# A change to a kernel

A Trainium2 kernel in raw Bass for eight cores. Each change is traced through the code before it is run; then its result is given, and at the end why.

## The inputs

From the reference program:

~~~python
D_MODEL = 1024
BATCH = 8
SEQ = 4096
DEPTH = 1
N_HEADS = 8
HEAD_DIM = 64
D_ATTN = N_HEADS * HEAD_DIM
BLOCK = 256
TOPK = 3
Q_CHUNK = 32
NUM_BUCKETS = 32
MAX_DISTANCE = 128
D_RNN = D_MODEL
RNN_BLOCKS = 16
RNN_BLOCK_DIM = D_RNN // RNN_BLOCKS
CONV_WIDTH = 4
LRU_C = 8.0
D_FF = 4 * D_MODEL
EPS = 1e-6
IN_SPLITS = (D_ATTN, D_ATTN, D_ATTN, D_RNN, D_RNN, D_MODEL, D_MODEL)
D_IN = sum(IN_SPLITS)
kernel_name = "hybrid_moba_rglru_gated_block"
def setup_inputs(seed: int = 0) -> dict:
    key = jax.random.key(seed)
    ks = jax.random.split(key, 20)
    L, D = DEPTH, D_MODEL
    nrm = lambda k, shape, s: jax.random.normal(k, shape, jnp.float32) * s
    u = jax.random.uniform(ks[13], (L, D_RNN), jnp.float32, minval=0.9, maxval=0.999)
    sa = u ** (1.0 / LRU_C)
    lam = jnp.log(sa) - jnp.log1p(-sa)
    return {
        "x": nrm(ks[0], (BATCH, SEQ, D), 1.0),
        "norm1_w": 1.0 + nrm(ks[1], (L, D), 0.02),
        "w_in": nrm(ks[2], (L, D, D_IN), D ** -0.5),
        "b_gate": nrm(ks[3], (L, 2, D), 0.1),
        "q_norm_w": 1.0 + nrm(ks[4], (L, HEAD_DIM), 0.02),
        "k_norm_w": 1.0 + nrm(ks[5], (L, HEAD_DIM), 0.02),
        "rel_bias": nrm(ks[6], (NUM_BUCKETS, N_HEADS), 0.2),
        "conv_w": nrm(ks[7], (L, CONV_WIDTH, D_RNN), CONV_WIDTH ** -0.5),
        "conv_b": nrm(ks[8], (L, D_RNN), 0.02),
        "w_rg_a": nrm(ks[9], (L, RNN_BLOCKS, RNN_BLOCK_DIM, RNN_BLOCK_DIM), RNN_BLOCK_DIM ** -0.5),
        "b_rg_a": nrm(ks[10], (L, D_RNN), 0.1),
        "w_rg_i": nrm(ks[11], (L, RNN_BLOCKS, RNN_BLOCK_DIM, RNN_BLOCK_DIM), RNN_BLOCK_DIM ** -0.5),
        "b_rg_i": nrm(ks[12], (L, D_RNN), 0.1),
        "lru_lambda": lam,
        "w_proj_attn": nrm(ks[14], (L, D_ATTN, D), D_ATTN ** -0.5),
        "w_proj_rnn": nrm(ks[15], (L, D_RNN, D), D_RNN ** -0.5),
        "w_out": nrm(ks[16], (L, D, D), D ** -0.5),
        "norm2_w": 1.0 + nrm(ks[17], (L, D), 0.02),
        "w_ff1": nrm(ks[18], (L, D, D_FF), D ** -0.5),
        "w_ff2": nrm(ks[19], (L, D_FF, D), D_FF ** -0.5),
    }
~~~

## The kernel

This version passes the check below. Parts that the changes do not touch are left out, as marked.

~~~python
import math
import heapq
import contextlib
import numpy as np
import ml_dtypes
import concourse.bass as bass
import concourse.mybir as mybir
from concourse.bass_utils import run_bass_kernel_spmd
F32 = mybir.dt.float32
BF16 = mybir.dt.bfloat16
AF = mybir.ActivationFunctionType
ALU = mybir.AluOpType
AX = mybir.AxisListType
S, D, NH, DH = 4096, 1024, 8, 64
DFF = 4096
NT, CH, NCH, TPC = 32, 512, 8, 4
NB = 16
EPS = 1e-6
NEG = -30000.0
NCORES = 8
class Op:
    __slots__ = ("eng", "fn", "reads", "writes", "dsem", "cost", "lat", "nbytes", "fam", "prio", "nowaw", "tag", "extra")
class Prog:
    ENGS = ("sync", "scalar", "vector", "gpsimd", "tensor")
    HOP = 120.0
    HOPT = 350.0
    FAMS = {"exp": (0,), "tanh": (0, 1), "gelu": (1,), "sqrt": (2,), "ln": (3,), "expln": (3,)}
    def __init__(self):
        self.ops = []
        self.regions = {}
        self.serial = 0
        self.bias = 0.0
        self.latest = {}
    def region(self, name, lo, hi):
        self.serial += 1
        self.regions[name] = (lo, hi, self.serial)
    def add(self, eng, fn, reads=(), writes=(), dsem=None, cost=100.0, lat=0.0, nbytes=0, fam=None, nowaw=False, tag="", extra=()):
        o = Op()
        o.extra = extra
        o.eng, o.fn, o.reads, o.writes, o.dsem = eng, fn, tuple(reads), tuple(writes), dsem
        o.cost, o.lat, o.nbytes, o.fam, o.nowaw, o.tag = cost, lat, nbytes, fam, nowaw, tag
        o.prio = len(self.ops) + self.bias
        self.ops.append(o)
        for k in o.writes:
            self.latest[k] = len(self.ops) - 1
        return len(self.ops) - 1
    def after(self, *keys):
        return tuple(self.latest[k] for k in keys)
# ... lines 49 to 198 left out
    WGAP = 700.0
# ... lines 200 to 241 left out
    def emit(self, nc, final_keys, filler=None):
# ... lines 243 to 249 left out
        def skip(j, i):
            return ops[j].eng == "tensor" and ops[i].eng == "tensor"
# ... lines 252 to 306 left out
        sems = {s: stack.enter_context(nc.semaphore(s.replace(":", "_"))) for s in names}
# ... lines 308 to 311 left out
        def run(ename, h):
            for i in order[ename]:
                for s, v in waits[i]:
                    h.wait_ge(sems[s], v)
                ins = ops[i].fn(h)
                if sig[i] is not None:
                    ins.then_inc(sems[sig[i][0]], 16 if ops[i].dsem is not None else 1)
            if ename == "sync":
                for s, v in fw.items():
                    h.wait_ge(sems[s], v)
# ... lines 322 to 324 left out
                def _(e):
                    run("sync", e)
                @block.scalar
                def _(e):
                    run("scalar", e)
                @block.vector
                def _(e):
                    run("vector", e)
                @block.gpsimd
                def _(e):
                    run("gpsimd", e)
                @block.tensor
                def _(e):
                    run("tensor", e)
def _t5_bucket(n):
    n = np.maximum(n, 0)
    nf = np.maximum(n, 1).astype(np.float32)
    large = 16 + (np.log(nf / np.float32(16)) / np.float32(math.log(8.0)) * np.float32(16)).astype(np.int32)
    large = np.minimum(large, 31)
    return np.where(n < 16, n, large)
def _host_consts():
    c = {}
    c["c_identb"] = np.eye(128, dtype=np.float32).astype(ml_dtypes.bfloat16)
    G = np.zeros((33, 384), np.float32)
# ... lines 349 to 357 left out
    E = np.zeros((16, S), np.float32)
# ... lines 359 to 376 left out
def build_nc():
    nc = bass.Bass("TRN2", target_bir_lowering=False)
    def dt_in(name, shape, dt=F32):
        return nc.dram_tensor(name, list(shape), dt, kind="ExternalInput").ap()
    def scr(name, shape, dt):
        return nc.dram_tensor(name, list(shape), dt, kind="Internal").ap()
# ... lines 383 to 393 left out
    qk_d = dt_in("qk_col", [128, 2])
    relb_d = dt_in("rel_bias", [32, NH])
    pvec_d = dt_in("pvec", [128, 8 * 11])
    cid_d = dt_in("c_identb", [128, 128], BF16)
# ... lines 398 to 401 left out
    outT_d = nc.dram_tensor("outT", [D, S], F32, kind="ExternalOutput").ap()
    scr_w = scr("scr_w", [NH, 384], F32)
    bt_s = scr("bt_s", [128, NH * 256], BF16)
    VW = 288
    q_s = scr("q_s", [NCH, 2, 128, 4, 256], BF16)
    k_s = scr("k_s", [NB, 128, 4, 256], BF16)
    v_s = scr("v_s", [128, NCH, NH, VW], BF16)
    t1_s = scr("t1_s", [NCH, 8, 128, 512], F32)
    rm_s = scr("rm_s", [NCH, 8, 128, 512], F32)
# ... lines 411 to 415 left out
    P = Prog()
# ... lines 417 to 419 left out
    peak = [0]
    def fsize(ap):
        n_ = 1
        for d_ in ap.shape[1:]:
            n_ *= d_
        return n_
    def alloc(name, shape, dtype):
        h = st[-1].enter_context(nc.sbuf_tensor("s_" + name, [128] + list(shape), dtype, align_bytes=64))
        esz = 4 if dtype == F32 else 2
        n_ = esz
        for s_ in shape:
            n_ *= s_
        lo = (cur[0] + 63) // 64 * 64
        cur[0] = lo + n_
        peak[0] = max(peak[0], cur[0])
        P.region(name, lo, lo + n_)
        full = (slice(None),) * (len(shape) + 1)
        return h[full]
    with root:
        banks = [root.enter_context(nc.psum_tensor("bank%d" % i, [128, 512], F32)) for i in range(8)]
        bankf = [b[:, :] for b in banks]
        bankb = [b[:, :].bitcast(BF16) for b in banks]
        def op(eng, meth, reads, writes, tag="", cost=None, **kw):
            lat = 0.0
            fam = None
            if eng == "tensor":
                nmov = fsize(kw["rhs"]) if "rhs" in kw else 128
                c_ = max(nmov / 2.4 + 2.6, 28.0)
                if "rhs" in kw and kw["rhs"].dtype == F32:
                    c_ *= 4
                lat = 170.0
            else:
                ref = kw.get("out", kw.get("ap", kw.get("in_")))
                nel = fsize(ref)
                src = kw.get("in_", kw.get("in0", None))
                ps = any(r[0] == "B" and len(r) == 2 for r in reads)
                if eng == "scalar":
                    nel = max(nel, fsize(src))
                    c_ = (nel + (172 if ps else 224)) / 1.2 + 10.0
                    for p_ in ("scale", "bias"):
                        if p_ in kw and not isinstance(kw[p_], (int, float)):
                            c_ += 90.0
                    lat = 90.0
                elif eng == "vector":
                    if meth == "tensor_reduce":
                        nel = fsize(src)
                    r_ = 1.0
                    if meth in ("tensor_copy", "tensor_scalar", "memset"):
                        if src is not None and src.dtype == BF16 and ref.dtype == BF16:
                            r_ = 0.5
                        elif not ps:
                            r_ = 0.5
                    if meth == "tensor_tensor_scan":
                        r_ = 2.1
                    if meth == "reciprocal":
                        r_ = 6.0
                    c_ = nel * r_ / 0.96 + (150.0 if ps else 130.0)
                    if meth == "scalar_tensor_tensor":
                        c_ += 50.0
                else:
                    c_ = nel * (1.8 if meth == "tensor_tensor" else 1.4) + 150.0
                    if kw.get("op", None) == ALU.pow:
                        c_ = nel * 170.0 + 400.0
                if eng == "scalar" and "func" in kw:
                    fam = {AF.Exp: "exp", AF.Tanh: "tanh", AF.Ln: "ln", AF.Sqrt: "sqrt", AF.Gelu_apprx_tanh: "gelu"}.get(kw["func"])
                    fam = kw.pop("fam", fam)
            if cost is not None:
                c_ = cost
            return P.add(eng, lambda e, m=meth, kw=kw: getattr(e, m)(**kw), reads, writes, cost=c_, lat=lat, fam=fam, tag=tag or (writes[0] if writes else ""))
        def dma(q, out, in_, dsem, reads, writes, nowaw=False, extra=()):
            esz = 4 if in_.dtype == F32 else 2
            nb = esz * in_.shape[0] * fsize(in_)
            return P.add(q, lambda e: e.dma_start(out=out, in_=in_), reads, writes, dsem=dsem,
                         cost=(1000.0 if q == "gpsimd" else 80.0), nbytes=nb, nowaw=nowaw, tag="dma:" + dsem, extra=extra)
        identb = alloc("identb", [128], BF16)
        pvec = alloc("pvec", [8, 11], F32)
        nwc = alloc("nwc", [8], F32)
        nsp = alloc("nsp", [8], F32)
        hbias = alloc("hbias", [8, 4], F32)
        tmp8 = alloc("tmp8", [8], F32)
        qkcol = alloc("qkcol", [2], F32)
        qkw = alloc("qkw", [1], F32)
        kmBD = alloc("kmBD", [4, 2, 16], BF16)
        mtab = alloc("mtab", [3, 16, 16], F32)
        onesf = alloc("onesf", [128], F32)
        BT = alloc("BT", [NH, 256], BF16)
        base2 = cur[0]
        st.append(contextlib.ExitStack())
        wx = [alloc("wx%d" % p, [8, 256], BF16) for p in range(4)]
        wy = [alloc("wy%d" % p, [8, 256], BF16) for p in range(4)]
        wbda = alloc("wbda", [8, 128], BF16)
        wbdi = alloc("wbdi", [8, 128], BF16)
        hstate = alloc("hstate", [16], F32)[:, 0:8]
        NR = 4
        xr = [alloc("xr%d" % i, [CH + 3], F32) for i in range(8)]
        endX = cur[0]
        st.append(contextlib.ExitStack())
        qc0 = alloc("qc0", [4, CH], BF16)
        kc0 = alloc("kc0", [4, CH], BF16)
        vc0 = alloc("vc0", [NH, VW], BF16)
        NPA = 4
        PTa = [alloc("PTa%d" % i, [CH], BF16) for i in range(NPA)]
        otma = alloc("otma", [4, 512], BF16)
        oTa = alloc("oTa", [4, CH], BF16)
        rcpa = alloc("rcpa", [4], F32)
        tabx = alloc("tabx", [NH], F32)
        Gs = alloc("Gs", [384], F32)
        wrow = alloc("wrow", [384], F32)
        Js = alloc("Js", [128], BF16)
        hk2 = alloc("hk2", [NH, 256], BF16)
        endA0 = cur[0]
        st.pop().close()
        cur[0] = endX
        RNAMES = (("cv", CH, F32), ("cvb", CH, BF16), ("rr", CH, F32), ("ii", CH, F32), ("aa", CH, F32), ("gq", CH, F32))
        cv, cvb, rr, ii, aa, gq = [[alloc("%s%d" % (nm, i), [n_], d_) for i in range(NR)] for nm, n_, d_ in RNAMES]
        endR = cur[0]
        assert endA0 <= endR
        NHB = 3
        hTb = [None] * 3
        for i in range(2):
            hTb[i] = alloc("hTb%d" % i, [TPC, 8, 128], BF16)
        NORN = 16
# ... lines 542 to 544 left out
        NXS, NHT = 4, 6
# ... lines 546 to 553 left out
        kst = [alloc("kstr%d" % i, [4, 256], BF16) for i in range(2)]
        vst = alloc("vst", [NH, VW], BF16)
        stat = alloc("stat", [4], F32)
        mhalf = alloc("mhalf", [16], F32)
# ... lines 558 to 560 left out
        hT = [alloc("hT%d" % i, [8, 128], BF16) for i in range(NHT)]
        pA_peak = cur[0]
        orn, wga, wgr, wpr = [], [], [], []
        tok_tiles = x_d.rearrange("(n p) d -> n p d", p=128)
        def load_x(t, extra=()):
            dma("sync", xs[t % NXS], tok_tiles[t], "x%d" % (t % NXS), [], ["xs%d" % (t % NXS)], extra=extra)
        dma("sync", identb, cid_d, "c0a", [], ["identb"])
        load_x(0)
        dma("sync", nw, nw_d, "c0b", [], ["nw"])
        for j in range(3):
            dma("gpsimd", wqkv[j], wqkv_d[j].rearrange("p (a b) -> p a b", a=8), "wqkv%d" % j, [], ["wqkv%d" % j], extra=P.after("xs%d" % j) if j else ())
            if j == 0:
                for t in range(1, NXS):
                    load_x(t)
        op("vector", "memset", [], ["mhalf"], ap=mhalf, constant=-0.5)
        dma("sync", qkcol, qk_d, "c0e", [], ["qkcol"])
        op("vector", "scalar_tensor_tensor", ["qkcol"], ["qkw"], out=qkw, in0=qkcol[:, 0:1], scalar=DH ** -0.5,
           in1=qkcol[:, 1:2], op0=ALU.mult, op1=ALU.mult)
        op("vector", "memset", [], ["kmBD"], ap=kmBD.rearrange("p a b c -> p (a b c)"), constant=0.0)
        op("vector", "memset", [], ["onesf"], ap=onesf, constant=1.0)
        op("vector", "memset", [], ["hstate"], ap=hstate, constant=0.0)
        for v_, vk in ((vc0, "vc0"), (vst, "vst")):
            op("gpsimd", "memset", [], [vk], ap=v_.rearrange("p a b -> p (a b)"), constant=1.0)
        def bias_table(late):
            op("vector", "memset", [], ["tabx"], ap=tabx[32:33, :], constant=NEG)
            dma("sync", tabx[0:32, :], relb_d, "c1a", [], ["tabx"], extra=late)
            dma("sync", Gs[0:33, :], cG_d, "c1b", [], ["Gs"], extra=late)
            dma("sync", Js, cJ_d, "c1c", [], ["Js"], extra=late)
        def bias_table1():
            b = tbank()
            op("tensor", "matmul", ["tabx", "Gs"], ["B%d" % b], out=bankf[b][0:8, 0:384], lhsT=tabx[0:33, :], rhs=Gs[0:33, :], start=True, stop=True)
            op("vector", "tensor_copy", ["B%d" % b], ["wrow"], out=wrow[0:8, :], in_=bankf[b][0:8, 0:384])
            dma("sync", scr_w, wrow[0:8, :], "c2", ["wrow"], ["scr_w"])
            dma("gpsimd", hk2, bass.AP(scr_w.tensor, 0, [[1, 128], [384, NH], [1, 256]]), "c3", ["scr_w"], ["hk2"])
        def bias_table2(g):
            b = rbank()
            op("tensor", "matmul", ["hk2", "Js"], ["B%d" % b], out=bankf[b], lhsT=Js, rhs=hk2[:, 2 * g:2 * g + 2, :].rearrange("p a b -> p (a b)"), start=True, stop=True)
            op("vector", "tensor_copy", ["B%d" % b], ["BT"], out=BT[:, 2 * g:2 * g + 2, :], in_=bankf[b].rearrange("p (a b) -> p a b", a=2, b=256))
        def ring(banks_):
            box = [0]
            def take():
                b = banks_[box[0] % len(banks_)]
                box[0] += 1
                return b
            return take
# ... lines 606 to 609 left out
        def FEn(t):
# ... lines 611 to 615 left out
            op("scalar", "activation", ["xs%d" % s], ["junk", "stat:%d" % sl], out=junk, in_=xs[s], func=AF.Square, scale=D ** -0.5, accum_out=stat[:, sl:sl + 1])
            op("gpsimd", "tensor_scalar", ["stat:%d" % sl], ["stat:%d" % sl], out=stat[:, sl:sl + 1], in0=stat[:, sl:sl + 1], scalar1=EPS, scalar2=None, op0=ALU.add)
            op("gpsimd", "tensor_tensor", ["stat:%d" % sl, "mhalf"], ["rstd:%d" % sl], out=rstd[:, sl:sl + 1], in0=stat[:, sl:sl + 1], in1=mhalf[:, 0:1], op=ALU.pow)
            op("vector", "scalar_tensor_tensor", ["xs%d" % s, "rstd:%d" % sl, "nw"], ["hb%d" % hi], out=hb[hi], in0=xs[s], scalar=rstd[:, sl:sl + 1],
               in1=nw, op0=ALU.mult, op1=ALU.mult)
# ... lines 621 to 628 left out
        def FEmm(t, j):
            hk = "hT%d" % (t % NHT)
            h_ = hT[t % NHT]
            b = abank()
            for dt_ in range(8):
                op("tensor", "matmul", [hk, "wqkv%d" % j], ["B%d" % b], tag="qkv", out=bankf[b], lhsT=h_[:, dt_, :],
                   rhs=wqkv[j][:, dt_, :], start=(dt_ == 0), stop=(dt_ == 7))
            return b
        def FEv(t):
            c, tl = t // TPC, t % TPC
            v_, vk = (vc0, "vc0") if c == 0 else (vst, "vst")
            b = FEmm(t, 2)
            op("scalar", "copy", ["B%d" % b], [vk], out=v_[:, :, 0:260].rearrange("p h (t e) -> p h t e", t=4)[:, :, tl, 0:64],
               in_=bankf[b].rearrange("p (a b) -> p a b", a=8, b=64))
            if tl == TPC - 1:
                dma("sync", v_s[:, c], v_, vk, [vk], ["v_s%d" % c])
        def FEp(t, j):
# ... lines 646 to 649 left out
            dst, dk = ((qa[s], "qa%d" % s), (ktm[s], "ktm%d" % s))[j]
            b = FEmm(t, j)
            op("scalar", "activation", ["B%d" % b], ["sq%d" % j], out=sq[j], in_=bankf[b], func=AF.Square, scale=DH ** -0.5)
            op("vector", "tensor_reduce", ["sq%d" % j], [sk], out=ss_, in_=sq[j].rearrange("p (a b) -> p a b", a=8, b=64), axis=AX.X, op=ALU.add)
            op("gpsimd", "tensor_scalar", [sk], [sk], out=ss_, in0=ss_, scalar1=EPS, scalar2=None, op0=ALU.add)
            op("gpsimd", "tensor_tensor", [sk, "mhalf"], [sk], out=ss_, in0=ss_, in1=mhalf[:, 0:8], op=ALU.pow)
            op("vector", "tensor_tensor", ["B%d" % b, sk], [dk], out=dst.rearrange("p (a b) -> p a b", a=8, b=64),
               in0=bankf[b].rearrange("p (a b) -> p a b", a=8, b=64), in1=ss_.unsqueeze(2).to_broadcast([128, 8, 64]), op=ALU.mult)
            g = (t // 2) % 2
            o_ = (t % 2) * 128
            nb_ = t // 2
            b = tbank()
            for hp in range(4):
                op("tensor", "transpose", [dk, "identb"], ["B%d" % b], out=bankb[b][:, hp * 128:(hp + 1) * 128], in_=dst[:, hp * 128:(hp + 1) * 128], identity=identb)
            src = bankb[b][:, 0:512].rearrange("p (a b) -> p a b", a=4, b=128)
            if c == 0:
                qk_, kk_, o_ = "qc0:%d" % t, "kc0:%d" % t, t * 128
                q_, k_ = qc0, kc0
            else:
                qk_, kk_ = "qstr%d" % g, "kstr%d" % g
                q_, k_ = qst[g], kst[g]
            if j == 0:
                op("vector", "tensor_copy", ["B%d" % b], [qk_], out=q_[:, :, o_:o_ + 128], in_=src)
                if t % 2 == 1 and c > 0:
                    dma("sync", q_s[c, nb_ % 2], q_, qk_, [qk_], ["q_s%d_%d" % (c, nb_ % 2)])
                return
            op("scalar", "activation", ["B%d" % b, "qkw"], [kk_], out=k_[:, :, o_:o_ + 128], in_=src, func=AF.Identity, scale=qkw)
            if t % 2 == 1:
                kks = [kk_] if c > 0 else ["kc0:%d" % (t - 1), kk_]
                k_ = k_ if c > 0 else kc0[:, :, (t - 1) * 128:(t + 1) * 128]
                dma("sync", k_s[nb_], k_, "kst%d" % g, kks, ["k_s%d" % nb_])
                if nb_ < NB - 1:
                    op("vector", "tensor_reduce", kks, ["kms"], out=kms, in_=k_, axis=AX.X, op=ALU.add)
                    for h2 in range(2):
                        op("vector", "tensor_scalar", ["kms"], ["kmBD:%d" % nb_], out=kmBD[h2 * 64:(h2 + 1) * 64, :, h2, nb_], in0=kms[h2 * 64:(h2 + 1) * 64, :],
                           scalar1=1.0 / 256, scalar2=None, op0=ALU.mult)
        def attention0():
            units = []
            n = [0]
            def unit(h, kt):
                def f():
                    hp, r0 = h // 2, (h % 2) * 64
                    q0 = kt * 128
                    nq = CH - q0
                    nb_ = min(256, nq)
                    pi = n[0] % NPA
                    n[0] += 1
                    op("tensor", "matmul", ["kc0:%d" % kt] + ["qc0:%d" % i for i in range(kt, 4)], ["B6"], tag="S0", out=bankf[6][:, 0:nq],
                       lhsT=kc0[r0:r0 + 64, hp, q0:q0 + 128], rhs=qc0[r0:r0 + 64, hp, q0:CH], start=True, stop=True)
                    op("vector", "tensor_tensor", ["B6", "BT"], ["B6"], tag="bias0", out=bankf[6][:, 0:nb_], in0=bankf[6][:, 0:nb_], in1=BT[:, h, 0:nb_], op=ALU.add)
                    op("scalar", "activation", ["B6"], ["PTa%d" % pi], out=PTa[pi][:, 0:nq], in_=bankf[6][:, 0:nq], func=AF.Exp, fam="expln")
                    for qt in range(kt, 4):
                        op("tensor", "matmul", ["PTa%d" % pi, "vc0"], ["B5"], tag="AV0", out=bankf[5][:, qt * 65:(qt + 1) * 65],
                           lhsT=PTa[pi][:, (qt - kt) * 128:(qt - kt + 1) * 128], rhs=vc0[:, h, kt * 65:(kt + 1) * 65], start=(kt == 0 and qt == 0),
                           stop=(kt == 3), skip_group_check=True)
                    if kt == 3:
                        o4 = bankf[5][:, 0:260].rearrange("p (a b) -> p a b", a=4, b=65)
                        op("vector", "reciprocal", ["B5"], ["rcpa"], out=rcpa, in_=o4[:, :, 64])
                        op("vector", "tensor_tensor", ["B5", "rcpa"], ["otma:%d" % h], out=otma[:, :, h * 64:(h + 1) * 64], in0=o4[:, :, 0:64],
                           in1=rcpa.unsqueeze(2).to_broadcast([128, 4, 64]), op=ALU.mult)
                return f
            def fin(qt):
                def f():
                    b = 5 + qt % 2
                    for g in range(4):
                        op("tensor", "transpose", ["otma:%d" % h for h in range(NH)] + ["identb"], ["B%d" % b], tag="oT0", out=bankb[b][:, g * 128:(g + 1) * 128],
                           in_=otma[:, qt, g * 128:(g + 1) * 128], identity=identb)
                    op("vector", "tensor_copy", ["B%d" % b], ["oTa:%d" % qt], out=oTa[:, :, qt * 128:(qt + 1) * 128],
                       in_=bankb[b][:, 0:512].rearrange("p (a b) -> p a b", a=4, b=128))
                    if qt == 3:
                        dma("sync", oT_s, oTa, "oTa", ["oTa:%d" % i for i in range(4)], ["oT_s"])
                return f
            return [unit(h, kt) for h in range(NH) for kt in range(4)] + [fin(qt) for qt in range(4)]
        wB = []
        for p in range(4):
# ... lines 725 to 729 left out
        def HLOAD(c):
            i = c % NHB
            dma("sync", hTb[i], h_s.rearrange("t p a b -> p t a b")[:, c * TPC:(c + 1) * TPC], "hTb%d" % i, ["h_s%d" % t for t in range(c * TPC, (c + 1) * TPC)], ["hTb%d" % i])
        def RNN(c, cts, bank):
            hk = ["hTb%d" % (c % NHB)]
            h_ = hTb[c % NHB]
            for ct in cts:
                r = ct % NR
                p = ct // 2
                o_ = (ct % 2) * 128
                bx, by = bank(), bank()
                for b, w_, wk in ((bx, wx[p], "wx%d" % p), (by, wy[p], "wy%d" % p)):
                    for dt_ in range(8):
                        op("tensor", "matmul", hk + [wk], ["B%d" % b], tag="xy", out=bankf[b], lhsT=w_[:, dt_, o_:o_ + 128], rhs=h_[:, :, dt_, :],
                           start=(dt_ == 0), stop=(dt_ == 7))
                if c == 0:
                    op("vector", "memset", [], ["xr%d:h" % ct], ap=xr[ct][:, 0:3], constant=0.0)
                else:
                    op("vector", "tensor_copy", ["xr%d:m" % ct], ["xr%d:h" % ct], out=xr[ct][:, 0:3], in_=xr[ct][:, CH:CH + 3])
# ... lines 749 to 752 left out
                for j in range(3):
                    op("vector", "scalar_tensor_tensor", ["xr%d:m" % ct, "xr%d:h" % ct, "pvec", "cv%d" % r], ["cv%d" % r], out=cv[r], in0=xr[ct][:, j:j + CH],
                       scalar=pvec[:, ct, j:j + 1], in1=cv[r], op0=ALU.mult, op1=ALU.add)
                op("gpsimd", "tensor_copy", ["cv%d" % r], ["cvb%d" % r], out=cvb[r], in_=cv[r])
        def RNN2(c, g, bank):
            cts = range(NR * g, NR * g + NR)
            for ct in cts:
                r = ct % NR
                ba, bi = bank(), bank()
                op("tensor", "matmul", ["cvb%d" % r, "wbda"], ["B%d" % ba], tag="ai", out=bankf[ba], lhsT=wbda[:, ct, :], rhs=cvb[r], start=True, stop=True)
                op("tensor", "matmul", ["cvb%d" % r, "wbdi"], ["B%d" % bi], tag="ai", out=bankf[bi], lhsT=wbdi[:, ct, :], rhs=cvb[r], start=True, stop=True)
                op("scalar", "activation", ["B%d" % ba, "hbias"], ["rr%d" % r], out=rr[r], in_=bankf[ba], func=AF.Tanh, scale=0.5, bias=hbias[:, ct, 0:1])
                op("scalar", "activation", ["B%d" % bi, "hbias"], ["ii%d" % r], out=ii[r], in_=bankf[bi], func=AF.Tanh, scale=0.5, bias=hbias[:, ct, 1:2])
            for ct in cts:
                r = ct % NR
                op("scalar", "activation", ["rr%d" % r, "nsp"], ["aa%d" % r], out=aa[r], in_=rr[r], func=AF.Exp, scale=nsp[:, ct:ct + 1], bias=nsp[:, ct:ct + 1])
                op("vector", "tensor_scalar", ["aa%d" % r], ["aa%d" % r], out=aa[r], in0=aa[r], scalar1=1.0, scalar2=None, op0=ALU.min)
                op("gpsimd", "tensor_tensor", ["aa%d" % r], ["rr%d" % r], out=rr[r], in0=aa[r], in1=aa[r], op=ALU.mult)
            for ct in cts:
                r = ct % NR
                op("scalar", "activation", ["rr%d" % r], ["rr%d" % r], out=rr[r], in_=rr[r], func=AF.Sqrt, scale=-0.25, bias=0.25)
            for ct in cts:
# ... lines 775 to 780 left out
                op("vector", "tensor_copy", ["ii%d" % r], ["hstate:%d" % ct], out=hstate[:, ct:ct + 1], in_=ii[r][:, CH - 1:CH])
                op("gpsimd", "tensor_tensor", ["ii%d" % r, "gq%d" % r], ["orn%d" % so], out=orn[so], in0=ii[r], in1=gq[r], op=ALU.mult)
        for t in range(4):
            FEn(t)
# ... lines 785 to 790 left out
        for t in range(4, NT):
# ... lines 792 to 795 left out
            FEv(t)
            if t % 2 == 0 and wB:
                w_, src, nm = wB.pop(0)
                dma("gpsimd", w_, src.rearrange("p (a b) -> p a b", a=8), nm, [], [nm], extra=P.after("hT%d" % (t % NHT)))
            if t == 6:
                late = P.after("hT%d" % (t % NHT))
# ... lines 802 to 806 left out
                op("vector", "tensor_scalar", ["tmp8"], ["nsp"], out=nsp, in0=tmp8, scalar1=-4.0, scalar2=None, op0=ALU.mult)
                for jj, src in enumerate((5, 6, 8, 9)):
                    op("vector", "tensor_scalar", ["pvec"], ["hbias"], out=hbias[:, :, jj], in0=pvec[:, :, src], scalar1=0.5, scalar2=None, op0=ALU.mult)
            if t == 5:
                bias_table(P.after("hT%d" % (t % NHT)))
# ... lines 812 to 853 left out
        def GA(c, m, bank):
# ... lines 855 to 862 left out
            if c == 0:
# ... lines 864 to 867 left out
                op("vector", "scalar_tensor_tensor", ["B%d" % b, "t1_%d" % s], ["t1_%d" % s], out=t1[s], in0=t1[s], scalar=1.0, in1=bankf[b], op0=ALU.add, op1=ALU.mult)
                if m % 2 == 1 and p < 2:
                    WPS(p + 2)
            dma("sync", t1_s[c, m], t1[s], "t1_%d" % s, ["t1_%d" % s], ["t1_s%d_%d" % (c, m)])
        def GR(c, m, bank):
            h_ = hTb[c % NHB]
            p, o_ = m // 2, (m % 2) * 128
            s = m % 2
            sos = [(c * 8 + i) % NORN for i in range(8)]
            b = bank()
            for dt_ in range(8):
                op("tensor", "matmul", ["hTb%d" % (c % NHB), "wgr%d" % p], ["B%d" % b], tag="gate", out=bankf[b], lhsT=wgr[p][:, dt_, o_:o_ + 128], rhs=h_[:, :, dt_, :],
                   start=(dt_ == 0), stop=(dt_ == 7))
            op("scalar", "activation", ["B%d" % b, "hbias"], ["t2_%d" % s], out=t2[s], in_=bankf[b], func=AF.Tanh, scale=0.5, bias=hbias[:, m, 3:4])
            b = bank()
            for kt in range(8):
                op("tensor", "matmul", ["orn%d" % sos[kt], "wpr%d" % p], ["B%d" % b], tag="pr", out=bankf[b], lhsT=wpr[p][:, kt, o_:o_ + 128],
                   rhs=orn[sos[kt]], start=(kt == 0), stop=(kt == 7))
            op("vector", "scalar_tensor_tensor", ["B%d" % b, "t2_%d" % s], ["t2_%d" % s], out=t2[s], in0=t2[s], scalar=1.0, in1=bankf[b], op0=ALU.add, op1=ALU.mult)
            if c == 0:
                dma("sync", t1x[s], t1_s[0, m], "t1x%d" % s, ["t1_s0_%d" % m], ["t1x%d" % s])
                op("gpsimd", "tensor_tensor", ["t2_%d" % s, "t1x%d" % s], ["mst%d" % s], out=mst[s], in0=t2[s], in1=t1x[s], op=ALU.add)
                dma("sync", mT_s[:, m, :], mst[s], "mst%d" % s, ["mst%d" % s], ["mT_s%d" % m])
                return
            dma("sync", rm_s[c, m], t2[s], "t2_%d" % s, ["t2_%d" % s], ["rm_s%d_%d" % (c, m)])
        wslab = [0]
        def WCAST(key):
            if wslab[0] < 16:
                i = wslab[0]
                dma("gpsimd", wff_s[i], wff_d[i], "wc%d" % (i % 4), [], ["wff_s%d" % i, "wcq%d" % (i % 4)], extra=P.after(key))
                wslab[0] += 1
        def WPS(p):
            dma("gpsimd", wps[p % 2], wpa_d.rearrange("p (k n) -> p k n", k=4)[:, :, p * 256:(p + 1) * 256], "wps%d" % (p % 2), [], ["wps%d" % (p % 2)])
        dma("sync", oTb, oT_s, "oTb", ["oT_s"], ["oTb"])
        for p in range(4):
            if p < 2:
                WPS(p)
            dma("gpsimd", wga[p], wr_d[2, p].rearrange("p (a b) -> p a b", a=8), "wga%d" % p, [], ["wga%d" % p])
        for p in range(4):
            dma("gpsimd", wgr[p], wr_d[3, p].rearrange("p (a b) -> p a b", a=8), "wgr%d" % p, [], ["wgr%d" % p])
            dma("gpsimd", wpr[p], wpr_d[p].rearrange("p (a b) -> p a b", a=8), "wpr%d" % p, [], ["wpr%d" % p])
        def stageB(s, g, between=None):
            if s + g > 0:
                RNN(s, range(NR * g, NR * g + NR), dbank)
            if g == 0 and 0 < s < NCH - 1:
                HLOAD(s + 1)
            for half in range(2):
# ... lines 915 to 922 left out
            if s == 1:
                if g == 0:
                    dma("gpsimd", wpo_s[:, 0:4 * D], wpa_d, "wc0", [], ["wpo_s0", "wcq0"], extra=P.after("orn8"))
                else:
                    dma("gpsimd", wpo_s[:, 4 * D:12 * D], wo_d, "wc1", [], ["wpo_s1", "wcq1"], extra=P.after("orn12"))
            elif s > 1:
                for _ in range(2):
# ... lines 930 to 939 left out
        mT = alloc("mT", [8, CH], BF16)
        kTr = [alloc("kTr0", [S], BF16)]
        sqt = [alloc("sqt%d" % i, [CH], F32) for i in range(2)]
        alloc("gap", [16], F32)
# ... lines 944 to 947 left out
        assert cur[0] <= endX, (cur[0], endX)
        qT = [alloc("qT%d" % i, [NH, CH], BF16) for i in (1, 0)][::-1]
        kTr.append(alloc("kTr1", [S], BF16))
        Vr = [alloc("Vr%d" % i, [NCH * VW], BF16) for i in range(2)]
        otm = alloc("otm", [4, 512], BF16)
        qp = alloc("qp", [4, CH], BF16)
        gm = alloc("gm", [NH, 16], F32)
        top8 = alloc("top8", [NH, 8], F32)
        m01 = alloc("m01", [NH, 16], F32)
        mskT = alloc("mskT", [CH], BF16)
        assert cur[0] <= endR, (cur[0], endR)
        NPT = 6
        PT = [alloc("PT%d" % i, [CH], BF16) for i in range(4)]
# ... lines 961 to 967 left out
        NRL = 2
# ... lines 969 to 971 left out
        NW = 4
        wsl = [alloc("wsl%d" % i, [4096], BF16) for i in range(2)]
        uT = alloc("uT", [16, CH], BF16)
        wsl += [alloc("wsl%d" % i, [4096], BF16) for i in (2, 3)]
        x1T += [alloc("x1T%d" % i, [CH], F32) for i in range(8, NX1)]
        oT[0] = alloc("oT0", [4, CH], BF16)
        rl.append(alloc("rl1", [CH], F32))
        t1r = [alloc("t1r%d" % i, [CH], F32) for i in range(2)]
        rmr = [alloc("rmr%d" % i, [CH], F32) for i in range(2)]
        p2_peak = cur[0]
        SB = [0, 1, 3]
        OB = [2, 4]
        DB = [5, 6, 7]
        sctr, octr, gctr, pctr, hctr = [0], [0], [0], [0], [0]
        def gbank():
            b = DB[gctr[0] % 3]
            gctr[0] += 1
            return b
        def QLOAD(c):
            s = c % 2
            ks = ["q_s%d_0" % c, "q_s%d_1" % c]
            if c > 1:
                for b in range(2):
                    dma("sync", qp[:, :, b * 256:(b + 1) * 256], q_s[c, b], "qp%d" % b, ks, ["qp:%d" % b])
            for h2 in range(2):
                for b in range(2):
                    dma("sync", qT[s].rearrange("p (a e) n -> p a e n", e=2)[0:64, :, h2, b * 256:(b + 1) * 256], q_s[c, b, h2 * 64:(h2 + 1) * 64],
                        "qT%d_%d%d" % (s, h2, b), ks, ["qT%d:%d%d" % (s, h2, b)])
        free3 = [False]
        def sbank(c):
            b = SB[sctr[0] % (3 if free3[0] else 2)]
            sctr[0] += 1
            return b
        def GM(c, tl):
            s = c % 2
            b = (c * TPC + tl) // 2
            if b >= 4:
                bk = sbank(c)
                for hp in range(4):
                    op("tensor", "matmul", ["qp:0", "qp:1"] + ["kmBD:%d" % i for i in range(b)] + ["kmBD"], ["B%d" % bk], tag="gm", out=bankf[bk][:, hp * 32:(hp + 1) * 32],
                       lhsT=qp[:, hp, tl * 128:(tl + 1) * 128], rhs=kmBD[:, hp, :, :].rearrange("p a b -> p (a b)"), start=True, stop=True)
                op("vector", "tensor_tensor", ["B%d" % bk, "mtab"], ["gm"], out=gm, in0=bankf[bk][:, 0:128].rearrange("p (a b) -> p a b", a=8, b=16),
                   in1=mtab[:, 0, b, :].unsqueeze(1).to_broadcast([128, 8, 16]), op=ALU.add)
                for h in range(NH):
                    op("vector", "max", ["gm"], ["top8:%d" % h], cost=150.0, out=top8[:, h, :], in_=gm[:, h, :])
                op("vector", "tensor_tensor", ["gm"] + ["top8:%d" % h for h in range(NH)], ["m01"], out=m01, in0=gm,
                   in1=top8[:, :, 2:3].to_broadcast([128, 8, 16]), op=ALU.is_lt)
                op("vector", "tensor_tensor", ["m01", "mtab"], ["maskb"], out=maskb.rearrange("p (a b) -> p a b", a=8), in0=m01,
                   in1=mtab[:, 1, b, :].unsqueeze(1).to_broadcast([128, 8, 16]), op=ALU.mult)
            else:
                op("vector", "tensor_copy", ["mtab"], ["maskb"], out=maskb.rearrange("p (a b) -> p a b", a=8),
                   in_=mtab[:, 2, b, :].unsqueeze(1).to_broadcast([128, 8, 16]))
            bk = sbank(c)
            op("tensor", "transpose", ["maskb", "identb"], ["B%d" % bk], out=bankb[bk][:, 0:128], in_=maskb, identity=identb)
            op("vector", "tensor_copy", ["B%d" % bk], ["mskT:%d" % tl], out=mskT[:, tl * 128:(tl + 1) * 128], in_=bankb[bk][:, 0:128])
            if tl == TPC - 1:
                for h in range(NH):
                    dma("sync", qT[s][64:80, h, :], mskT[h * 16:(h + 1) * 16, :], "mk%d" % h, ["mskT:%d" % i for i in range(TPC)], ["qT%d:m%d" % (s, h)])
        egeo = [None, None]
        kvuse = [[], []]
        def KVLOAD(c, h):
            s = hctr[0] % 2
            hctr[0] += 1
            n = c + 1
            g = min(c, 4)
            if egeo[s] != g and c > 1:
                egeo[s] = g
                dma("sync", kTr[s][64:80, :], cE_d[g], "cE%d" % s, [], ["kTr%d:E" % s])
            hn = PACK(c)
            ks = ["k_s%d" % i for i in range(2 * n)]
            used = tuple(kvuse[s])
            kvuse[s] = []
            for i in range(hn):
                r0 = ((h + i) % 2) * 64
                dma("sync", kTr[s][0:64, i * n * 512:(i + 1) * n * 512].rearrange("p (b n) -> p b n", n=256),
                    k_s.rearrange("b p a n -> p a b n")[r0:r0 + 64, (h + i) // 2, 0:2 * n], "kTr%d_%d" % (s, i), ks, ["kTr%d:%d" % (s, i)], nowaw=True, extra=used)
                dma("sync", Vr[s][:, i * n * VW:(i + 1) * n * VW].rearrange("p (b n) -> p b n", b=n), v_s[:, 0:n, h + i],
                    "Vr%d_%d" % (s, i), ["v_s%d" % i for i in range(n)], ["Vr%d:%d" % (s, i)], nowaw=True, extra=used)
            return s
        def PACK(c):
            return {1: 4, 2: 2, 3: 2}.get(c, 1)
        def attention(c):
            s = c % 2
            units = []
            box = {}
            def head(h):
                nk = 4 * c + 4
                hi = h % PACK(c)
                def unit(kt):
                    def f():
                        if kt == 0:
                            if hi == 0:
                                box["s"] = KVLOAD(c, h)
                            box["ob"] = OB[octr[0] % 2]
                            octr[0] += 1
                        ks = box["s"]
                        ob = box["ob"]
                        sb = sbank(c)
                        pi = pctr[0] % NPT
                        pctr[0] += 1
                        q0 = max(0, kt - 4 * c) * 128
                        nq = CH - q0
                        bias = None
                        if kt == 4 * c - 1:
                            bias = (0, 128, 128)
                        elif kt >= 4 * c:
                            bias = (q0, 0, min(256, nq))
                        v0 = (hi * (c + 1) + kt // 4) * VW + (kt % 4) * 65
                        qk = ["qT%d:%d0" % (s, h % 2), "qT%d:%d1" % (s, h % 2)]
                        kr = 64
                        if c > 1:
                            qk += ["qT%d:m%d" % (s, h), "kTr%d:E" % ks]
                            kr = 80
                        op("tensor", "matmul", ["kTr%d:%d" % (ks, hi)] + qk, ["B%d" % sb], tag="S", out=bankf[sb][:, 0:nq],
                           lhsT=kTr[ks][0:kr, hi * nk * 128 + kt * 128:hi * nk * 128 + (kt + 1) * 128], rhs=qT[s][0:kr, h, q0:CH], start=True, stop=True)
                        if bias is not None:
                            qb, b0, nb_ = bias
                            sl_ = bankf[sb][:, qb - q0:qb - q0 + nb_]
                            op("vector", "tensor_tensor", ["B%d" % sb, "BT"], ["B%d" % sb], tag="bias", out=sl_, in0=sl_, in1=BT[:, h, b0:b0 + nb_], op=ALU.add)
                        op("scalar", "activation", ["B%d" % sb], ["PT%d" % pi], out=PT[pi][:, 0:nq], in_=bankf[sb][:, 0:nq], func=AF.Exp, fam="expln")
                        for qt in range(q0 // 128, 4):
                            last = op("tensor", "matmul", ["PT%d" % pi, "Vr%d:%d" % (ks, hi)], ["B%d" % ob], tag="AV", out=bankf[ob][:, qt * 65:(qt + 1) * 65],
                               lhsT=PT[pi][:, qt * 128 - q0:(qt + 1) * 128 - q0], rhs=Vr[ks][:, v0:v0 + 65], start=(kt == 0 and qt == 0),
                               stop=(kt == nk - 1), skip_group_check=True)
                        if kt == nk - 1:
                            kvuse[ks].append(last)
                            o4 = bankf[ob][:, 0:260].rearrange("p (a b) -> p a b", a=4, b=65)
                            op("vector", "reciprocal", ["B%d" % ob], ["rcp"], out=rcp, in_=o4[:, :, 64])
                            op("vector", "tensor_tensor", ["B%d" % ob, "rcp"], ["otm:%d" % h], out=otm[:, :, h * 64:(h + 1) * 64], in0=o4[:, :, 0:64],
                               in1=rcp.unsqueeze(2).to_broadcast([128, 4, 64]), op=ALU.mult)
                    return f
                return [((CH - max(0, kt - 4 * c) * 128) / 2.4 + 120.0, unit(kt)) for kt in range(nk)]
            units.append((0.0, lambda: QLOAD(c)))
            if c > 1:
                units += [(100.0, lambda tl=tl: GM(c, tl)) for tl in range(TPC)]
            for h in range(NH):
                units += head(h)
            def fin(qt):
                def f():
                    bk = sbank(c)
                    for g in range(4):
                        op("tensor", "transpose", ["otm:%d" % h for h in range(NH)] + ["identb"], ["B%d" % bk], tag="oT", out=bankb[bk][:, g * 128:(g + 1) * 128],
                           in_=otm[:, qt, g * 128:(g + 1) * 128], identity=identb)
                    op("vector", "tensor_copy", ["B%d" % bk], ["oT%d:%d" % (s, qt)], out=oT[s][:, :, qt * 128:(qt + 1) * 128],
                       in_=bankb[bk][:, 0:512].rearrange("p (a b) -> p a b", a=4, b=128))
                return f
# ... lines 1118 to 1121 left out
        def WLOAD():
            i = wctr[0]
            if i >= NCH * 16:
                return
            wctr[0] += 1
            s = i % NW
            dma("sync", wsl[s], wff_s[i % 16], "wsl%d" % s, ["wff_s%d" % (i % 16)], ["wsl%d" % s])
        def gating(c):
            s = c % 2
            def unit(m):
                def f():
                    r = m % 2
                    ta, tk, ra, rk = t1r[r], "t1r%d" % r, rmr[r], "rmr%d" % r
                    dma("sync", ta, t1_s[c, m], tk, ["t1_s%d_%d" % (c, m)], [tk])
                    dma("sync", ra, rm_s[c, m], rk, ["rm_s%d_%d" % (c, m)], [rk])
                    b = gbank()
                    for kt in range(4):
                        op("tensor", "matmul", ["oT%d:%d" % (s, i) for i in range(4)] + ["wpa"], ["B%d" % b], tag="pa", out=bankf[b], lhsT=wpa[:, kt, m * 128:(m + 1) * 128],
                           rhs=oT[s][:, kt, :], start=(kt == 0), stop=(kt == 3))
                    op("vector", "scalar_tensor_tensor", ["B%d" % b, tk], [tk], out=ta, in0=ta, scalar=1.0, in1=bankf[b], op0=ALU.add, op1=ALU.mult)
                    op("gpsimd" if m % 2 == 0 else "vector", "tensor_tensor", [tk, rk], ["mT:%d" % m], out=mT[:, m, :], in0=ta, in1=ra, op=ALU.add)
                return f
            return [(870.0, unit(m)) for m in range(8)]
        def outproj(c):
            def unit(dt_):
                def f():
                    xi = (c * 8 + dt_) % NX1
                    xk = "x1T%d" % xi
                    dma("sync", x1T[xi], xT_d[dt_ * 128:(dt_ + 1) * 128, c * CH:(c + 1) * CH], "xl%d" % xi, [], [xk])
                    b = gbank()
                    for kt in range(8):
                        op("tensor", "matmul", ["mT:%d" % i for i in range(8)] + ["wo:0", "wo:1"], ["B%d" % b], tag="op", out=bankf[b], lhsT=wo[:, kt, dt_ * 128:(dt_ + 1) * 128],
                           rhs=mT[:, kt, :], start=(kt == 0), stop=(kt == 7))
                    op("vector", "scalar_tensor_tensor", ["B%d" % b, xk], [xk], out=x1T[xi], in0=bankf[b], scalar=0.5, in1=x1T[xi], op0=ALU.mult, op1=ALU.add)
                    if dt_ == 0:
                        op("scalar", "activation", [xk], ["ss"], out=ss, in_=x1T[xi], func=AF.Square, scale=D ** -0.5)
                    else:
                        q_ = dt_ % 2
                        op("scalar", "activation", [xk], ["sqt%d" % q_], out=sqt[q_], in_=x1T[xi], func=AF.Square, scale=D ** -0.5)
                        op("vector" if dt_ == 7 else "gpsimd", "tensor_tensor", ["sqt%d" % q_, "ss"], ["ss"], out=ss, in0=ss, in1=sqt[q_], op=ALU.add)
                    if dt_ == 7:
                        b2 = gbank()
                        op("tensor", "matmul", ["ss", "onesf"], ["B%d" % b2], tag="nrm", out=bankf[b2], lhsT=onesf, rhs=ss, start=True, stop=True)
                        op("scalar", "activation", ["B%d" % b2], ["rs2"], out=rs2, in_=bankf[b2], func=AF.Ln, bias=EPS)
                        op("scalar", "activation", ["rs2"], ["rs2"], out=rs2, in_=rs2, func=AF.Exp, scale=-0.5, fam="expln")
                        for d2 in range(8):
                            xj = (c * 8 + d2) % NX1
                            op("vector", "scalar_tensor_tensor", ["x1T%d" % xj, "rs2", "nwc"], ["h2T:%d" % d2], out=h2T[:, d2, :], in0=x1T[xj], scalar=nwc[:, d2:d2 + 1],
                               in1=rs2, op0=ALU.mult, op1=ALU.mult)
                return f
# ... lines 1172 to 1174 left out
        def W1(c, half):
            def unit(f_):
                def f():
                    if f_ % 4 == 0:
                        WLOAD()
                    s = wuse[0] % NW
                    if f_ % 4 == 3:
                        wuse[0] += 1
                    w_ = wsl[s].rearrange("p (a b) -> p a b", a=8)
                    b = gbank()
                    r = rctr[0] % NRL
                    rctr[0] += 1
                    for dt_ in range(8):
                        op("tensor", "matmul", ["h2T:%d" % dt_, "wsl%d" % s], ["B%d" % b], tag="W1", out=bankf[b], lhsT=w_[:, dt_, (f_ % 4) * 128:(f_ % 4 + 1) * 128],
                           rhs=h2T[:, dt_, :], start=(dt_ == 0), stop=(dt_ == 7))
                    op("scalar", "activation", ["B%d" % b], ["rl%d" % r], out=rl[r], in_=bankf[b], func=AF.Relu)
                    op("gpsimd" if f_ % 3 == 2 else "vector", "tensor_tensor", ["rl%d" % r], ["uT:%d" % f_], out=uT[:, f_, :], in0=rl[r], in1=rl[r], op=ALU.mult)
                return f
            return [(1730.0, unit(f_)) for f_ in range(16)]
        def W2(c, half):
            def unit(dt_):
                def f():
                    if dt_ % 2 == 0:
                        WLOAD()
                    s = wuse[0] % NW
                    if dt_ % 2 == 1:
                        wuse[0] += 1
                    w_ = wsl[s].rearrange("p (a b c) -> p a b c", a=2, b=16)
                    xi = (c * 8 + dt_) % NX1
                    xk = "x1T%d" % xi
                    b = gbank()
                    for f_ in range(16):
                        op("tensor", "matmul", ["uT:%d" % f_, "wsl%d" % s], ["B%d" % b], tag="W2", out=bankf[b], lhsT=w_[:, dt_ % 2, f_, :],
                           rhs=uT[:, f_, :], start=(f_ == 0), stop=(f_ == 15))
                    op("vector", "tensor_tensor", ["B%d" % b, xk], [xk], out=x1T[xi], in0=bankf[b], in1=x1T[xi], op=ALU.add)
                    if half == 1:
                        dma("sync", outT_d[dt_ * 128:(dt_ + 1) * 128, c * CH:(c + 1) * CH], x1T[xi], "xs%d" % xi, [xk], ["out%d_%d" % (c, dt_)])
                return f
# ... lines 1213 to 1217 left out
        def KVLOAD(c, h):
            return first.pop() if first else kv1(c, h)
        wpo = wpo_s.rearrange("p (a b) -> p a b", a=12)
        def early():
            for i in range(2):
                dma("sync", mT[:, 4 * i:4 * i + 4, :], mT_s[:, 4 * i:4 * i + 4, :], "mT%d" % i, ["mT_s%d" % m for m in range(4 * i, 4 * i + 4)], ["mT:%d" % m for m in range(4 * i, 4 * i + 4)])
                dma("sync", wo[:, 4 * i:4 * i + 4, :], wpo[:, 4 + 4 * i:8 + 4 * i, :], "wo", ["wpo_s1"], ["wo:%d" % i])
# ... lines 1225 to 1229 left out
        def gate1u(m):
            def f():
                GR(NCH - 1, m, gbank7)
                if m == 7:
                    free3[0] = True
            return f
        dense = []
        marks = {}
        def extend(us):
            dense.extend(us)
# ... lines 1240 to 1286 left out
        def fill(e, b):
            return e.matmul(out=bankf[b], lhsT=ones, rhs=ones.unsqueeze(1).to_broadcast([128, 4, 128]), start=True, stop=True)
# ... lines 1289 to 1294 left out
    def f(a):
        return np.ascontiguousarray(np.asarray(a, dtype=np.float32))
    def ktile(w, cols):
        k, n = w.shape
        return np.ascontiguousarray(w.reshape(k // 128, 128, n // cols, cols).transpose(2, 1, 0, 3)).reshape(n // cols, 128, (k // 128) * cols)
# ... lines 1300 to 1324 left out
    qk = np.stack([f(inputs["q_norm_w"][0]), f(inputs["k_norm_w"][0])], axis=1)
# ... lines 1326 to 1334 left out
def kernel(**inputs):
    x = np.asarray(inputs["x"], dtype=np.float32)
    shared = _prep_inputs(inputs)
    nc = build_nc()
    in_maps = []
    for i in range(NCORES):
        m = dict(shared)
        m["x"] = np.ascontiguousarray(x[i])
        m["xT"] = np.ascontiguousarray(x[i].T)
        in_maps.append(m)
    res = run_bass_kernel_spmd(nc, in_maps, core_ids=list(range(NCORES)))
    return np.stack([np.ascontiguousarray(np.asarray(r["outT"], dtype=np.float32).T) for r in res.results], axis=0)
~~~

## The check

Each version is built for the chip and then run in the instruction-level simulator with its race detector on. The run must end, and the outputs must be finite and agree with the reference within bounds. A version can fail by a data race, a semaphore race, a deadlock, NaN or inf, wrong values, a read of memory that it has not written, or a refusal by the build. The simulator fills memory that was never written with NaN and refuses most reads of bytes that still belong to an earlier tile.

## Change 1, to the kernel above

~~~diff
--- before.py
+++ after.py
@@ -514,7 +514,7 @@
         xr = [alloc("xr%d" % i, [CH + 3], F32) for i in range(8)]
         endX = cur[0]
         st.append(contextlib.ExitStack())
-        qc0 = alloc("qc0", [4, CH], BF16)
+        qc0 = alloc("qc0", [NH, CH], BF16)
         kc0 = alloc("kc0", [4, CH], BF16)
         vc0 = alloc("vc0", [NH, VW], BF16)
         NPA = 4
@@ -579,6 +579,8 @@
         op("vector", "memset", [], ["kmBD"], ap=kmBD.rearrange("p a b c -> p (a b c)"), constant=0.0)
         op("vector", "memset", [], ["onesf"], ap=onesf, constant=1.0)
         op("vector", "memset", [], ["hstate"], ap=hstate, constant=0.0)
+        for h2 in range(2):
+            op("vector", "memset", [], ["qc0:z"], ap=qc0.rearrange("p (a e) n -> p a e n", e=2)[(1 - h2) * 64:(2 - h2) * 64, :, h2, :], constant=0.0)
         for v_, vk in ((vc0, "vc0"), (vst, "vst")):
             op("gpsimd", "memset", [], [vk], ap=v_.rearrange("p a b -> p (a b)"), constant=1.0)
         def bias_table(late):
@@ -668,6 +670,11 @@
             else:
                 qk_, kk_ = "qstr%d" % g, "kstr%d" % g
                 q_, k_ = qst[g], kst[g]
+            if j == 0 and c == 0:
+                for h2 in range(2):
+                    op("vector", "tensor_copy", ["B%d" % b, "qc0:z"], [qk_], out=q_.rearrange("p (a e) n -> p a e n", e=2)[h2 * 64:(h2 + 1) * 64, :, h2, o_:o_ + 128],
+                       in_=src[h2 * 64:(h2 + 1) * 64])
+                return
             if j == 0:
                 op("vector", "tensor_copy", ["B%d" % b], [qk_], out=q_[:, :, o_:o_ + 128], in_=src)
                 if t % 2 == 1 and c > 0:
@@ -688,14 +695,14 @@
             n = [0]
             def unit(h, kt):
                 def f():
-                    hp, r0 = h // 2, (h % 2) * 64
+                    hp = h // 2
                     q0 = kt * 128
                     nq = CH - q0
                     nb_ = min(256, nq)
                     pi = n[0] % NPA
                     n[0] += 1
                     op("tensor", "matmul", ["kc0:%d" % kt] + ["qc0:%d" % i for i in range(kt, 4)], ["B6"], tag="S0", out=bankf[6][:, 0:nq],
-                       lhsT=kc0[r0:r0 + 64, hp, q0:q0 + 128], rhs=qc0[r0:r0 + 64, hp, q0:CH], start=True, stop=True)
+                       lhsT=kc0[:, hp, q0:q0 + 128], rhs=qc0[:, h, q0:CH], start=True, stop=True)
                     op("vector", "tensor_tensor", ["B6", "BT"], ["B6"], tag="bias0", out=bankf[6][:, 0:nb_], in0=bankf[6][:, 0:nb_], in1=BT[:, h, 0:nb_], op=ALU.add)
                     op("scalar", "activation", ["B6"], ["PTa%d" % pi], out=PTa[pi][:, 0:nq], in_=bankf[6][:, 0:nq], func=AF.Exp, fam="expln")
                     for qt in range(kt, 4):
@@ -990,6 +997,9 @@
         def QLOAD(c):
             s = c % 2
             ks = ["q_s%d_0" % c, "q_s%d_1" % c]
+            if c == 1:
+                for h in range(0, NH, 4):
+                    op("gpsimd", "memset", [], ["qT%d:m%d" % (s, i) for i in range(h, h + 4)], ap=qT[s][64:80, h:h + 4, :], constant=0.0)
             if c > 1:
                 for b in range(2):
                     dma("sync", qp[:, :, b * 256:(b + 1) * 256], q_s[c, b], "qp%d" % b, ks, ["qp:%d" % b])
@@ -1034,7 +1044,7 @@
             hctr[0] += 1
             n = c + 1
             g = min(c, 4)
-            if egeo[s] != g and c > 1:
+            if egeo[s] != g:
                 egeo[s] = g
                 dma("sync", kTr[s][64:80, :], cE_d[g], "cE%d" % s, [], ["kTr%d:E" % s])
             hn = PACK(c)
@@ -1077,11 +1087,8 @@
                         elif kt >= 4 * c:
                             bias = (q0, 0, min(256, nq))
                         v0 = (hi * (c + 1) + kt // 4) * VW + (kt % 4) * 65
-                        qk = ["qT%d:%d0" % (s, h % 2), "qT%d:%d1" % (s, h % 2)]
-                        kr = 64
-                        if c > 1:
-                            qk += ["qT%d:m%d" % (s, h), "kTr%d:E" % ks]
-                            kr = 80
+                        qk = ["qT%d:%d0" % (s, h % 2), "qT%d:%d1" % (s, h % 2), "qT%d:m%d" % (s, h), "kTr%d:E" % ks]
+                        kr = 80
                         op("tensor", "matmul", ["kTr%d:%d" % (ks, hi)] + qk, ["B%d" % sb], tag="S", out=bankf[sb][:, 0:nq],
                            lhsT=kTr[ks][0:kr, hi * nk * 128 + kt * 128:hi * nk * 128 + (kt + 1) * 128], rhs=qT[s][0:kr, h, q0:CH], start=True, stop=True)
                         if bias is not None:
~~~

### Trace

1. The hunks, in order.
- Hunk 1: `qc0` grows from [4, 512] to [8, 512] bf16; every later buffer of the A0 block moves up.
- Hunk 2: two VectorE memsets zero half of `qc0`, key "qc0:z".
- Hunk 3: for j == 0, c == 0, two half-partition copies from the PSUM bank into `qc0`, key "qc0:t".
- Hunk 4: the S0 matmul into bank 6 contracts over 128 partitions instead of 64.
- Hunk 5: two GpSimd memsets zero `qT[1][64:80]` for c == 1, keys "qT1:m0" to "qT1:m7".
- Hunk 6: the `cE_d[g]` DMA into `kTr[s][64:80]` also runs for c == 1; semaphores "cE0", "cE1", `egeo`.
- Hunk 7: the S matmul always uses `kr = 80` and reads both extra keys.

2. Space. Does `assert endA0 <= endR` still hold? Both blocks start at `endX`.
A0 block in bytes per partition: qc0 8192, kc0 4096, vc0 8×288×2 = 4608, PTa 4×1024 = 4096, otma 4096, oTa 4096; sum 29184.
Then rcpa 16 (slot 64) → 29248; tabx 32 (slot 64) → 29312; Gs 1536 → 30848; wrow 1536 → 32384; Js 256 → 32640; hk2 4096 → 36736.
R block: five fp32 names × 4 × 2048 = 40960, plus cvb 4×1024 = 4096; total 45056.
36736 ≤ 45056, with 8320 spare. `cur[0] = endX` resets afterwards, so no later address and no peak moves.

3. The zeroing of `qc0`. The view "p (a e) n -> p a e n" with e = 2 gives head h = 2a + e.
h2 = 0: partitions 64:128, heads 0, 2, 4, 6. h2 = 1: partitions 0:64, heads 1, 3, 5, 7. Each covers all 512 columns.
The pattern is 64 partitions × [4 with step 1024, 512 with step 1]; partitions come from dim 0, the start is 0 or 64. Both operands are legal for VectorE in SBUF.
The two memsets touch disjoint bytes and carry one key, as the first writers of `qc0`.

4. The split copies. `src` is `bankb[b][:, 0:512]` as [128, 4, 128]; transpose hp puts feature columns hp×128.. on partitions, so head 2hp lies on 0:64 and head 2hp+1 on 64:128.
h2 = 0 writes partitions 0:64, even heads; h2 = 1 writes 64:128, odd heads. Shapes are [64, 4, 128] on both sides, with equal start partitions.
t = 0, 1, 3 give `o_` = 0, 128, 384; the four tiles fill columns 0:512.
Copies and memsets are exact complements, so every byte of `qc0` is written once. One PSUM input, read as bf16 at offset 0: legal.
Both copies read "B%d" after the four transposes, on VectorE as the single copy did. The early `return` drops only the old copy; its DMA needed `c > 0`.

5. Is the S0 matmul ordered after the memsets? Its read list has "kc0:kt" and "qc0:kt..3", not "qc0:z".
The copies list `"qc0:z"` among their reads, so memset → copy → matmul forms a chain. Both memsets and both copies share keys on one engine; the last writer of each key follows the first in the VectorE queue, which the Trainium skill, PSUM — Partial Sum Buffer, states is strict FIFO. How `deps` links two writers of one key is left out.
The read of "qc0:z" in hunk 3 is the line that closes this.

6. S0 values. h = 0, kt = 0: lhsT `kc0[:, 0, 0:128]` [128, 128], rhs `qc0[:, 0, 0:512]`; rows 64:128 of rhs are zero, leaving k_head0 · q_head0.
h = 3, kt = 2: hp = 1, q0 = 256, nq = 256; rows 0:64 of `qc0[:, 3]` are zero, rows 64:128 meet head 3 of `kc0`.
h = 7, kt = 3: hp = 3, nq = 128, columns 384:512.
The other head's keys are finite and written on all 128 partitions by the Identity activation under "kc0:kt", so zero times them adds zero. Output stays within bank 6, `start=True`.

7. The `qT[1]` mask rows. QLOAD(1): s = 1; h = 0 covers heads 0:4, h = 4 heads 4:8, partitions 64:80, 4×512 contiguous bf16. GpSimd on SBUF, one core's 16 partitions.
The matmul for c = 1 reads "qT1:m%d" for its head, written by that memset and no one else before.
The q DMAs of QLOAD write `[0:64]` only, so the memsets and DMAs never share bytes.
Next writer: GM(3, 3) DMAs into `qT[1][64:80, h, :]` under "qT1:mh". The c = 1 matmuls now read that key, which gives the write-after-read edge.
`qT[1]` overlays earlier buffers; the key begins with the allocation name "qT1", the same form as the DMA keys, and `P.region` records it. The region handling is left out. All 80 rows are thus written under read keys.

8. The `cE` load at c = 1. g = min(1, 4) = 1, PACK(1) = 4, so KVLOAD runs at h = 0 and h = 4, taking slots 0 and 1 by `hctr`; `egeo` is None in both, so each loads `cE_d[1]`.
Is index 1 in bounds? The passing code indexes 2, 3 and 4 of the same axis, so 1 exists.
Columns read: hi×8×128 + kt×128, largest 3×1024 + 7×128 + 128 = 4096 = S. The DMA writes `kTr[s][64:80, :]`, all 4096 columns.
The content of `cE_d[1]` comes from `_host_consts`, left out; only `E = np.zeros((16, S))` is printed. Any finite content is cancelled by the zero rows of step 7.
The first KVLOAD goes through `first.pop()`, its making partly left out; it returns the slot that the same body filled.

9. Reload at c = 2. g = 2 differs from `egeo` = 1, so "kTr0:E" is written a second time. The DMA has no `nowaw`; the c = 1 S matmuls read "kTr0:E", so the reload is a write after those reads and after the first DMA.
Semaphore "cE0" now counts 16 (c = 1), 32, 48, 64 (c = 4), formerly 16, 32, 48. Each DMA is chained behind readers that waited for the one before, so one is in flight at a time. The Trainium skill, DMA: Bandwidth & Descriptors, warns of two DMAs in flight on one semaphore; the chain excludes it.
The k loads write `[0:64]` under other keys and are disjoint from rows 64:80.

10. Cycles and removed waits. The removed `if c > 1` block only added reads, so no wait is lost. New edges run from earlier-added to later-added ops. The memsets sit among other GpSimd work (`mT` adds, `uT` products) on unrelated bytes; the queue order comes from `schedule`, left out. An 80-row contraction from partition 0 is the shape already built for c > 1.

11. Weighing. Space fits, every newly read byte has a writer under a key the reader reaches, and the products added are zero. The riskiest new access is the S0 read of the zeroed halves of `qc0`, closed by the copies' read of `"qc0:z"`; next is the GpSimd memset onto overlaid `qT[1]`, keyed "qT1:m". A changed schedule could expose a latent race, but the printed lines show none. The version is forecast to pass.

Verdict before the run: it passes the check (chance of passing: 85 in 100).

### Result

The version failed with a data race.

~~~text
RaceCondition: Serialization hazard (Pool instruction with Q7 core 4 writing SBUF partitions 64-79 then Pool instruction with Q7 core 0 writing SBUF partitions 64-79): the earlier instruction is Pool instruction #446 and engine Pool is only synchronized with Pool instructions through #442 when the current instruction issues; two Q7 cores both reading, or both writing, the same 16 SBUF partitions at the same time can corrupt data and hang the Pool engine (seen on trn2 hardware). Make the Pool engine wait for the earlier instruction's completion before it issues the current one.
Earlier instruction:
I-11701 :  PL TensorTensor out=[dt.bfloat16@s_orn15_set:[[512, 128], [1, 512]]] in=[dt.float32@s_ii3_set:[[512, 128], [1, 512]], dt.float32@s_gq3_set:[[512, 128], [1, 512]]] op=AluOpType.mult  update:S[e_gpsimd]++1
Current instruction:
I-11702 :  PL Memset out=[dt.bfloat16@s_qT1_set+262144:[[4096, 16], [1, 2048]]] mode=Const constant=0  update:S[e_gpsimd]++1
~~~

## Trying a fix

The message pairs Pool #446, the `orn15` product of `ii3` and `gq3` in `RNN2`, with the memset that hunk 5 adds to `QLOAD`. The product starts at partition 0, so Q7 core 4 writes partitions 64-79. The memset `ap=qT[s][64:80, h:h + 4, :]` starts at partition 64, and cores count from there, so core 0 writes them. No byte is shared, so no key gives an edge; Pool is synchronized only through #442, and queue order does not bind the cores. Step 7 counted one core's partitions and missed which core. A repair can keep the zeroing off Pool or add a Pool completion wait. VectorE removes both memsets from every such pair, later Pool work included. Every other printed Pool compute operand starts at partition 0.

~~~diff
--- before.py
+++ after.py
@@ -1000,5 +1000,5 @@
             if c == 1:
                 for h in range(0, NH, 4):
-                    op("gpsimd", "memset", [], ["qT%d:m%d" % (s, i) for i in range(h, h + 4)], ap=qT[s][64:80, h:h + 4, :], constant=0.0)
+                    op("vector", "memset", [], ["qT%d:m%d" % (s, i) for i in range(h, h + 4)], ap=qT[s][64:80, h:h + 4, :], constant=0.0)
             if c > 1:
                 for b in range(2):
~~~

Both memsets leave Pool, so no printed Pool compute instruction starts off partition 0 and the core mapping stays uniform. The keys, bytes and readers are unchanged. On VectorE the memset needs cross-engine waits for earlier users of the overlaid bytes, which the same keys and regions should supply; that handling is left out. Space does not change. The main risk is a fault in the c = 1 `cE` load or the new schedule that this race hid, which seems small. Chance of passing: 87 in 100.

The patched version passed the check.

The run confirms that with the zeroing on VectorE the race is gone and no second fault shows; the patched version was not run on a chip. The patch cures the fault: the memsets are no longer Pool instructions, so they no longer put core 0 on partitions 64-79, while the same zero bytes keep their keys and readers. It gives up only the placement on Pool, adding two memsets to the VectorE queue. That VectorE waits for the earlier users of the overlaid bytes rests on left-out lines and on the run.

## Why change 1 failed

The deciding rule comes from the message: two Q7 cores must not both read, or both write, the same 16 partitions at once, and it names partitions, not bytes. The Trainium skill, GPSIMD Engine Reference, agrees that consecutive Pool instructions are no barrier between cores. Before the change every printed GpSimd compute op started at partition 0, so a partition group kept one core. The message reports corruption and hangs seen on trn2.

The trace in hindsight. Step 10 went wrong: "The memsets sit among other GpSimd work (`mT` adds, `uT` products) on unrelated bytes". It took disjoint bytes to make neighbouring Pool instructions safe, and it missed the `orn` product of `RNN2`. Step 7 had noted "GpSimd on SBUF, one core's 16 partitions" without asking which core, or whether the preceding Pool instruction was complete. The queue order is left out, but any neighbour would have raised the question: the slice `[64:80]` on GpSimd is printed, and the memset's read list is `[]`. Its write keys name only `qT1`, so no printed key ties it to the `orn` product. Step 11 ranked this memset second, but for the overlay of `qT[1]`; its statement that the printed lines show no latent race was too strong. The space total of step 2 and the bounds and semaphore counts of steps 8 and 9 recount correctly, and the patched version passed with those parts of the change in place.

To carry over. When a change adds a GpSimd compute instruction whose operand starts at another partition than those of its Pool neighbours, such as `[64:80]` among operands that start at 0, work out which core serves each group of 16 partitions. Where two different cores both read, or both write, one group, even in different tensors, the later instruction must wait for the completion of the earlier one, whichever of the two is the added one; disjoint bytes and queue order do not close that step.
